# A change to a kernel

A Trainium2 kernel in raw Bass for eight cores. Each change is traced through the code before it is run; then its result is given, and at the end why.

## The inputs

From the reference program:

~~~python
D_MODEL = 1024
BATCH = 16
SEQ = 2048
DEPTH = 2
CHUNK = 64
N_MIXERS = 2
N_A = (DEPTH + 1) // 2
N_B = DEPTH // 2
CONV_W = 3
CONV_GROUPS = 16
HG_EXPAND = 128
HG_HEADS = D_MODEL // HG_EXPAND
HG_DV = D_MODEL // HG_HEADS
MEM_LEN = 256
X_HEADS = 4
X_HEAD_DIM = D_MODEL // X_HEADS
D_FF = ((8 * D_MODEL // 3 + 255) // 256) * 256
EPS = 1e-6
kernel_name = "hybrid_shortconv_hgrn2_memxattn"
def setup_inputs(seed: int = 0) -> dict:
    key = jax.random.key(seed)
    ks = jax.random.split(key, 24)
    d = D_MODEL
    def w(k, shape, fan_in):
        return jax.random.normal(k, shape, jnp.float32) * fan_in ** -0.5
    def gain(k, shape):
        return 1.0 + 0.02 * jax.random.normal(k, shape, jnp.float32)
    return {
        "x": jax.random.normal(ks[0], (BATCH, SEQ, d), jnp.float32),
        "mem": jax.random.normal(ks[1], (BATCH, MEM_LEN, d), jnp.float32),
        "norm_mix": gain(ks[2], (DEPTH, d)),
        "conv_w_in": w(ks[3], (N_A, d, 3 * d), d),
        "conv_w": w(ks[4], (N_A, CONV_W, d), CONV_W),
        "conv_w_out": w(ks[5], (N_A, d, d), d),
        "hgrn_w_in": w(ks[6], (N_B, d, 4 * d), d),
        "hgrn_w_out": w(ks[7], (N_B, d, d), d),
        "hgrn_norm": gain(ks[8], (N_B, d)),
        "hgrn_lb": 0.5 * jax.random.normal(ks[9], (DEPTH, d), jnp.float32),
        "norm_xattn": gain(ks[10], (DEPTH, d)),
        "norm_mem": gain(ks[11], (DEPTH, d)),
        "xattn_w_q": w(ks[12], (DEPTH, d, d), d),
        "xattn_w_kv": w(ks[13], (DEPTH, d, 2 * d), d),
        "xattn_w_o": w(ks[14], (DEPTH, d, d), d),
        "norm_ffn": gain(ks[15], (DEPTH, d)),
        "ffn_w_in": w(ks[16], (DEPTH, d, 2 * D_FF), d),
        "ffn_w_out": w(ks[17], (DEPTH, D_FF, d), D_FF),
        "final_norm": gain(ks[18], (d,)),
    }
~~~

## The kernel

This version passes the check below. Parts that the changes do not touch are left out, as marked.

~~~python
import numpy as np
from contextlib import ExitStack
import concourse.bass as bass
import concourse.mybir as mybir
from concourse.bass_utils import run_bass_kernel_spmd
F32 = mybir.dt.float32
BF16 = mybir.dt.bfloat16
U16 = mybir.dt.uint16
ALU = mybir.AluOpType
AF = mybir.ActivationFunctionType
AX = mybir.AxisListType
D = 1024
# ... lines 13 to 15 left out
NSLOT = 4
FFN_GROUPS = ((0, 8), (8, 8), (16, 6))
# ... lines 18 to 24 left out
        self.at = {}
# ... lines 26 to 32 left out
    def inc(self, name, key, by=1):
        self.count[name] = self.count.get(name, 0) + by
        self.at[(name, key)] = self.count[name]
        return self.sem(name), by
# ... lines 37 to 47 left out
    def wait_ge(self, name, key):
        v = self.led.value(name, key)
        if v > self.seen.get(name, 0):
            self.seen[name] = v
            self.e.wait_ge(self.led.sem(name), v)
def ffn_pairs(gi):
    f0, nf = FFN_GROUPS[gi]
# ... lines 55 to 74 left out
        for gi, (f0, nf) in enumerate(FFN_GROUPS):
# ... lines 76 to 83 left out
        for (wn, li, turned, r0, nkc, c0, ncol, dc) in blocks:
# ... lines 85 to 87 left out
CST_NAMES = ["g_mix0", "g_xa0", "g_mem0", "g_ffn0", "g_mix1", "g_xa1", "g_mem1", "g_ffn1",
             "g_fin", "gn", "cw0", "cw1", "cw2", "lb0", "lb1"]
CST_OFF = {n: 8 * i for i, n in enumerate(CST_NAMES)}
# ... lines 91 to 108 left out
def make_steps(NSEQ, NT):
    steps = []
    def add(kind, s, l, info, *uses):
# ... lines 112 to 119 stand in the diff
    def hat(l, k, cb):
        add("hat", 0, l, (k, cb), ("wqT" if k == "k" else "wo", l, cb // 4))
# ... lines 122 to 151 stand in the diff
            for i, (m, f) in enumerate(((4, kv), (5, kv), (6, hat), (7, hat))):
                for tt in range(NT):
                    conv(s, m, tt)
                    f(0, "k", 4 * (i % 2) + tt)
            for tt in range(NT):
# ... lines 157 to 213 stand in the diff
    steps = make_steps(NSEQ, NT)
    stream = []
    place = {}
# ... lines 217 to 229 left out
    xd = nc.dram_tensor("xT", [NSEQ, D, S], F32, kind="ExternalInput").ap()
    md = nc.dram_tensor("memT", [NSEQ, D, MEM], F32, kind="ExternalInput").ap()
    wpd = nc.dram_tensor("wp", [len(WEIGHTS), 128, 8 * 512], F32, kind="ExternalInput").ap()
    cstd = nc.dram_tensor("cst", [128, NCST], F32, kind="ExternalInput").ap()
    ctabd = nc.dram_tensor("ctab", [128, 256], F32, kind="ExternalInput").ap()
    od = nc.dram_tensor("outT", [NSEQ, D, S], F32, kind="ExternalOutput").ap()
    memd = nc.dram_tensor("memn1", [128, 8 * 512], BF16, kind="Internal").ap()
    hatd = nc.dram_tensor("hat", [2, 2, NSEQ, 2, 128, 8, 512], BF16, kind="Internal").ap()
    es = ExitStack()
    sb = lambda name, shape, dt: es.enter_context(nc.sbuf_tensor(name, shape, dt))
    xT = sb("xT_sb", [128, 8, S], F32)
# ... lines 241 to 247 stand in the diff
    maskb = sb("maskb", [128, 128], BF16)
    lbt = sb("lbt", [128, 32], F32)
    sml = sb("sml", [128, 48], F32)
    car = sb("car", [128, 16], F32)
    mid = sb("mid", [128, 8], F32)
    carry = sb("carry", [128, 4], F32)
    dl = sb("dl", [128, 8], F32)
    dco = sb("dco", [128, 16], F32)
    PS = es.enter_context(nc.psum_tensor("ps", [128, 8 * 512], F32))
    led = Ledger(nc, es, table)
    inc = led.inc
# ... lines 259 to 261 left out
    def wf(k0, n):
        return W[:, int(k0 * 256):int(k0 * 256) + n]
    def wb(k0, n):
        return W[:, int(k0 * 256):int(k0 * 256) + n // 2].bitcast(BF16)
    def cc(name, c):
        o = CST_OFF[name] + c
# ... lines 268 to 280 stand in the diff
        if l == 1 and c >= 8:
            return aT[:, 6 + (c - 8) // 4, ((c - 8) % 4) * 512:((c - 8) % 4) * 512 + 512]
        return wb(MEMN_AT[l], 4096)[:, c * 512 + m0:c * 512 + m0 + n]
    def memraw(c):
        return wf(8, 4096)[:, c * 512:(c + 1) * 512]
    def kvT(d, m0, n):
        return wb(8, 4096)[:, d * 512 + m0:d * 512 + m0 + n]
    def stage(l, n):
        return wb(16 + 4 * (n % STAGES[l]), 2048)
# ... lines 290 to 322 left out
        s, name, tt = key
# ... lines 324 to 330 left out
    def tensor_program(e):
        pe = Engine(e, led)
        ring = {"banks": list(range(8)), "n": 0, "freed": {}}
        def take(key, freed, b=None):
# ... lines 335 to 342 left out
        def piece(k):
            pe.wait_ge("slot%d" % (k % NSLOT), k)
            return slots[k % NSLOT]
        def norm_sums(key, b=None):
            ps = take(("nrm", key), ("nrm_ln", key), b)
            for c in range(8):
# ... lines 349 to 367 stand in the diff
            if l == 0:
                pe.wait_ge("nrm_h", ((0, "mem", 0, 0), 7))
            else:
                pe.wait_ge("mld", 0)
            ps = take(("pkv", l, kv, d), ("pkv%d" % (d % 2), (l, kv, d)))
            for kc in range(8):
                mm = e.matmul(ps, lhsT=slot[:, kc, j * 128:(j + 1) * 128], rhs=memn(l, kc), start=(kc == 0), stop=(kc == 7))
            mm.then_inc(*inc("pe_pkv", (l, kv, d)))
            return "pe_pkv", (l, kv, d)
        def fold(i, l, kv, cb):
            slot = piece(piece_no(i))
            c = cb % 4
            for h in range(4):
# ... lines 381 to 389 left out
                mm.then_inc(*inc("pe_hat", (l, kv, cb, h)))
            return "pe_hat", (l, kv, cb, 3)
        def out_tile(slot, s, l, name, p, nkc, tt):
            for mo in range(4):
                key = (s, l, name, p, tt, mo)
                ps = take(("out",) + key, ("o_x", key))
                for kc in range(nkc):
                    mm = e.matmul(ps, lhsT=slot[:, kc, mo * 128:(mo + 1) * 128], rhs=aT[:, kc, tsl(tt)],
                                  start=(kc == 0), stop=(kc == nkc - 1))
                mm.then_inc(*inc("pe_out", key))
        def out(i, s, l, info):
            name, p, nkc, tt = info
            slot = piece(piece_no(i))
            if name == "conv":
                pe.wait_ge("cv_a", (s, 7, tt))
            elif name == "xa":
                pe.wait_ge("sx_t", (s, l, 16 + 4 * tt + 3))
            else:
                pe.wait_ge("ff_a", (s, l, int(name[3:]), nkc - 1, tt))
            out_tile(slot, s, l, name, p, nkc, tt)
            return "pe_out", (s, l, name, p, tt, 3)
# ... lines 411 to 423 stand in the diff
            return "pe_ffn", (key, 1)
        def turn(s, l, i):
            key = (s, l, i)
            ps = take(("tp", key), ("sx_t", key)).bitcast(BF16)
            pe.wait_ge("sx_n", key)
            for q in range(4):
                mm = e.transpose(blk(ps, q), blk(expP[i % 8], q), identb[:])
            mm.then_inc(*inc("pe_tp", key))
        def scores(st, s, l):
# ... lines 433 to 445 stand in the diff
            led.ends[piece_no(st)] = ("pe_sc", (s, l, 15))
            led.ends[piece_no(st, 1)] = ("pe_sc", (s, l, 31))
        def turns(s, l):
            for i in range(27, 32):
                turn(s, l, i)
        def hgrn(k0, s):
            def project(j, sec, h):
                g, tt = j // 4, j % 4
                slot = piece(k0 + 2 * g + (0 if sec < 2 else 1))
# ... lines 455 to 465 stand in the diff
                        t0 = tt * 512 + (2 * h + x) * 128
                        for kc in range(8):
                            mm = e.matmul(ps[:, x * 256:(x + 1) * 256], lhsT=hT[:, kc, t0:t0 + 128], rhs=slot[:, kc, 256:512],
                                          start=(x == 0 and kc == 0), stop=(x == 1 and kc == 7))
                if h == 1:
                    mm.then_inc(*inc(name, (s, j)))
                    if tt == 3 and sec in (1, 3):
                        led.ends[k0 + 2 * g + sec // 2] = (name, (s, j))
# ... lines 474 to 480 left out
            def attend(n, h):
                ps = take(("A", s, n, h), ("d_m", (s, n, h)), 5 + h)
                pe.wait_ge("d_q", (s, n))
                for b in range(4):
                    c0 = (4 * h + b) * 128
                    mm = e.matmul(ps[:, b * 128 + 64:b * 128 + 128], lhsT=h_k2[:, c0:c0 + 128],
                                  rhs=h_q2[n % 2][:, c0 + 64:c0 + 128], start=(b == 0), stop=(b == 3))
                    if b == 0:
                        for x in range(4):
                            c1 = (4 * h + x) * 128
                            e.matmul(ps[0:64, x * 128:x * 128 + 64], lhsT=h_k2[:, c1:c1 + 64],
                                     rhs=h_q2[n % 2][:, c1:c1 + 64], start=False, stop=False)
                mm.then_inc(*inc("h_A", (s, n, h)))
# ... lines 494 to 507 left out
            def close(n):
# ... lines 509 to 518 left out
                        pe.wait_ge("p_Sd", (s, n, h, b))
                        mm = e.matmul(blk(ps, b), lhsT=blk(h_Sd, 4 * h + b), rhs=blk(h_q2[n % 2], 4 * h + b),
                                      start=False, stop=(b == 3))
# ... lines 522 to 540 stand in the diff
                    square_sums(j - 2)
                project(j, 3, 0)
                project(j, 3, 1)
# ... lines 544 to 551 left out
            attend(n, 0)
            attend(n, 1)
# ... lines 554 to 574 left out
        pe.wait_ge("setup", 0)
        for i, (kind, s, l, info, _) in enumerate(steps):
# ... lines 577 to 598 left out
    def scalar_program(e):
        act = Engine(e, led)
        chain = {}
        def norm_ready(key, c):
            s, name, tt = key
            if name == "mix0":
# ... lines 605 to 608 left out
            elif name == "mem":
                act.wait_ge("mem", 0)
            else:
                stage_of = {"xa0": (0, "conv"), "xa1": (1, "hgrn"), "ffn0": (0, "xa"), "ffn1": (1, "xa"),
# ... lines 613 to 636 stand in the diff
            e.activation(out=r, in_=r, func=AF.Exp, scale=-0.5).then_inc(*inc("nrm_r", key))
        state = {"conv": [], "ffn": []}
        def conv(s, m, tt):
            k = (s, m, tt)
            done = state["conv"]
            two = done[-2] if len(done) > 1 else None
            i = len(done) % 2
            done.append(k)
            vb, uz = vcar[i], wf(2 * i, 512)
            act.wait_ge("pe_conv", k + (2,))
            if two is not None:
                act.wait_ge("cv_a", two)
            e.activation(out=uz, in_=bank(bank_of(("conv",) + k + (2,))), func=AF.Copy).then_inc(*inc("cv_u", k))
            if tt > 0:
                act.wait_ge("cv_c", (s, m, tt - 1))
                e.activation(out=vb[:, 0:2], in_=car[:, 2 * m:2 * m + 2], func=AF.Copy).then_inc(*inc("cv_h", k))
            act.wait_ge("cv_v", k)
            e.activation(out=uz, in_=vb[:, 2:514], func=AF.Copy, scale=cc("cw2", m)).then_inc(*inc("cv_z2", k))
            if tt + 1 < NT:
                if tt > 0:
                    act.wait_ge("cv_h", k)
                e.activation(out=car[:, 2 * m:2 * m + 2], in_=vb[:, 512:514], func=AF.Copy).then_inc(*inc("cv_c", k))
# ... lines 659 to 662 left out
        def fold(l, kv, cb):
# ... lines 664 to 666 left out
            for h in (0, 2):
                act.wait_ge("pe_hat", (l, kv, cb, h))
                e.activation(out=hat_to(l, kv, n, h), in_=hat_from(l, kv, cb, h), func=AF.Copy,
                             scale=1.0 / 16.0 if kv == "k" else 1.0).then_inc(*inc("hat0", (l, kv, cb, h)))
        def ffn_in(s, l, info):
            gi, lc0, tt = info
            for l2 in range(2):
                key = (s, l, gi, lc0 + l2, tt)
                done = state["ffn"]
                act.wait_ge("pe_ffn", (key, 0))
                if len(done) >= 2:
                    act.wait_ge("ff_a", done[-2])
# ... lines 679 to 684 stand in the diff
                if i >= 8:
                    act.wait_ge("pe_tp", (s, l, i - 8))
                ps = bank(bank_of(("sc", key)))
                c0 = 6 * (i % 8)
                for hh in range(2):
# ... lines 690 to 697 stand in the diff
                if n >= 1:
                    act.wait_ge("d_k", (s, n - 1))
# ... lines 700 to 716 left out
            def logs(j):
                g = j // 4
                act.wait_ge("a_T", (s, j))
                for h in range(2):
                    c = 2 * g + h
                    last = e.activation(out=half(h_L, h), in_=half(hT_T, h), func=AF.Ln, scale=lbt[:, c:c + 1], bias=lbt[:, 8 + c:9 + c])
                last.then_inc(*inc("a_ln", (s, j)))
# ... lines 724 to 726 left out
            def roots(n):
# ... lines 728 to 730 left out
                e.activation(out=h_ri, in_=bank(4, 2), func=AF.Ln, bias=EPS, scale=1.0 / 128.0).then_inc(*inc("a_rl", (s, n)))
                act.wait_ge("a_rl", (s, n))
                e.activation(out=h_ri, in_=h_ri, func=AF.Exp, scale=-0.5).then_inc(*inc("a_r", (s, n)))
            def squares(n):
                act.wait_ge("h_O", (s, n))
                e.activation(out=h_o2, in_=bank(6, 2), func=AF.Square).then_inc(*inc("a_sq", (s, n)))
# ... lines 737 to 748 stand in the diff
                values(j)
                if j >= 1:
                    squares(j - 1)
            n = NU - 1
            exps(n)
# ... lines 754 to 768 stand in the diff
            elif kind == "kv":
                keys_values(l, *info)
# ... lines 771 to 779 stand in the diff
                scores(s, l)
            elif kind == "hgrn":
                hgrn(s)
    def vector_program(e):
        dve = Engine(e, led)
        def norm_apply(key, cs=range(8)):
            s, name, tt = key
            dst = xT if name == "fin" else hT
            dve.wait_ge("nrm_r", key)
            for c in cs:
                e.scalar_tensor_tensor(out=dst[:, c, tsl(tt)], in0=norm_src(key, c), scalar=cc(gname[name], c), in1=nrm_f(key),
                                       op0=ALU.mult, op1=ALU.mult).then_inc(*inc("nrm_h", (key, c)))
        def memory_apply(l, c0):
            key = (0, "mem", 0)
            dve.wait_ge("nrm_r", key)
            for c in range(c0, c0 + 4):
                e.scalar_tensor_tensor(out=memn(l, c + 8 * l), in0=memraw(c), scalar=cc("g_mem%d" % l, c), in1=nrm_f(key),
                                       op0=ALU.mult, op1=ALU.mult).then_inc(*inc("nrm_h", (key + (l,), c)))
        state = {"conv": []}
        def conv(s, m, tt):
            k = (s, m, tt)
            done = state["conv"]
            two = done[-2] if len(done) > 1 else None
            i = len(done) % 2
            done.append(k)
            vb, uz = vcar[i], wf(2 * i, 512)
            if two is not None:
                dve.wait_ge("cv_z2", two)
                if two[2] + 1 < NT:
                    dve.wait_ge("cv_c", two)
            if tt == 0:
                e.memset(vb[:, 0:2], 0.0).then_inc(*inc("cv_m", k))
            dve.wait_ge("pe_conv", k + (1,))
            dve.wait_ge("cv_u", k)
            e.tensor_tensor(out=vb[:, 2:514], in0=bank(bank_of(("conv",) + k + (1,))), in1=uz,
                            op=ALU.mult).then_inc(*inc("cv_v", k))
            dve.wait_ge("cv_z2", k)
            if tt == 0:
                dve.wait_ge("cv_m", k)
            else:
                dve.wait_ge("cv_h", k)
            e.scalar_tensor_tensor(out=uz, in0=vb[:, 1:513], scalar=cc("cw1", m), in1=uz, op0=ALU.mult,
                                   op1=ALU.add).then_inc(*inc("cv_z1", k))
            dve.wait_ge("cv_z1", k)
            e.scalar_tensor_tensor(out=uz, in0=vb[:, 0:512], scalar=cc("cw0", m), in1=uz, op0=ALU.mult,
                                   op1=ALU.add).then_inc(*inc("cv_z0", k))
            dve.wait_ge("cv_z0", k)
            dve.wait_ge("pe_conv", k + (0,))
            if s == 0 and m == 6:
                dve.wait_ge("mst", 0)
            e.tensor_tensor(out=aT[:, m, tsl(tt)], in0=bank(bank_of(("conv",) + k + (0,))), in1=uz,
                            op=ALU.mult).then_inc(*inc("cv_a", k))
# ... lines 832 to 835 left out
        def fold(l, kv, cb):
# ... lines 837 to 839 left out
            for h in (1, 3):
                dve.wait_ge("pe_hat", (l, kv, cb, h))
                e.tensor_scalar(out=hat_to(l, kv, n, h), in0=hat_from(l, kv, cb, h), scalar1=1.0 / 16.0 if kv == "k" else 1.0,
                                scalar2=None, op0=ALU.mult).then_inc(*inc("hat1", (l, kv, cb, h)))
        def add_tile(s, l, name, p, tt):
            for mo in range(4):
# ... lines 846 to 850 left out
                e.tensor_tensor(out=xT[:, ca, tsl(tt)], in0=bank(bank_of(("out",) + key)), in1=xT[:, ca, tsl(tt)],
                                op=ALU.add).then_inc(*inc("o_x", key))
        def ffn_in(s, l, info):
            gi, lc0, tt = info
            for l2 in range(2):
# ... lines 856 to 858 left out
                e.tensor_tensor(out=aT[:, lc0 + l2, tsl(tt)], in0=bank(bank_of(("ffn", key, 1))), in1=silu_buf[l2],
                                op=ALU.mult).then_inc(*inc("ff_a", key))
# ... lines 861 to 866 left out
        def scores(s, l):
# ... lines 868 to 874 left out
            def weigh(i):
                key = (s, l, i)
                c0 = 6 * (i % 8)
                dve.wait_ge("sx_e", key)
                e.reciprocal(out=sml[:, c0 + 4:c0 + 6], in_=sml[:, c0 + 2:c0 + 4]).then_inc(*inc("sx_r", key))
                dve.wait_ge("sx_r", key)
                for hh in range(2):
                    pr = expP[i % 8][:, hh * 256:(hh + 1) * 256]
                    last = e.tensor_scalar(out=pr, in0=pr, scalar1=sml[:, c0 + 4 + hh:c0 + 5 + hh], scalar2=None, op0=ALU.mult)
                last.then_inc(*inc("sx_n", key))
# ... lines 885 to 896 stand in the diff
        def hgrn(s):
            if s == 0:
                for n in range(12, 16):
                    dve.wait_ge("st%d" % (n % 4), (1, n))
            e.memset(wf(28, 512), 0.0).then_inc(*inc("d_z", s))
            mid4 = mid[:].rearrange("p (h b) -> p h b", h=2)
            dl4 = dl[:].rearrange("p (h b) -> p h b", h=2)
            def scan(j):
                tt = j % 4
                dve.wait_ge("a_ln", (s, j))
                for h in range(2):
                    last = e.tensor_tensor_scan(out=half(h_L, h), data0=onesw, data1=half(h_L, h), initial=0.0,
                                                op0=ALU.mult, op1=ALU.add)
                last.then_inc(*inc("d_sc", (s, j)))
# ... lines 911 to 919 left out
                e.tensor_tensor(out=carry[:, 2 * (j % 2):2 * (j % 2) + 2], in0=h_L[:, 511:1024:512], in1=mid4[:, :, 3], op=ALU.subtract).then_inc(*inc("d_car", (s, j)))
                dve.wait_ge("d_car", (s, j))
                L8 = h_L.rearrange("p (c t) -> p c t", c=8)
                e.tensor_tensor(out=L8, in0=L8, in1=mid[:].unsqueeze(2).to_broadcast([128, 8, 128]),
                                op=ALU.subtract).then_inc(*inc("d_an", (s, j)))
            def finish(n):
# ... lines 926 to 931 left out
                for h in range(2):
                    last = e.scalar_tensor_tensor(out=half(h_y, h), in0=bank(6 + h), scalar=cc("gn", 2 * g + h),
                                                  in1=aT[:, 2 * g + h, tsl(tt)], op0=ALU.mult, op1=ALU.mult)
                last.then_inc(*inc("d_y", (s, n)))
            def closing(n):
# ... lines 937 to 939 left out
                e.tensor_tensor(out=aT[:, 2 * g:2 * g + 2, tsl(tt)], in0=h_y.rearrange("p (h t) -> p h t", h=2),
                                in1=h_ri.rearrange("p (h t) -> p h t", h=2), op=ALU.mult).then_inc(*inc("d_f", (s, n)))
            def decay(n):
# ... lines 943 to 945 left out
                e.scalar_tensor_tensor(out=h_k2, in0=hT_T, scalar=1.0, in1=h_E, op0=ALU.subtract, op1=ALU.mult).then_inc(*inc("d_k", (s, n)))
                dve.wait_ge("a_eb", (s, n))
                dve.wait_ge("a_qs", (s, n))
                for h in range(2):
                    c = 2 * g + h
                    last = e.scalar_tensor_tensor(out=half(h_q2[n % 2], h), in0=half(h_qs, h), scalar=lbt[:, 16 + c:17 + c],
                                                  in1=half(h_L, h), op0=ALU.mult, op1=ALU.mult)
                last.then_inc(*inc("d_q", (s, n)))
# ... lines 954 to 965 left out
            def states(n):
# ... lines 967 to 969 left out
                for h in range(2):
                    dve.wait_ge("h_P", (s, n, h))
                    ps = bank(7 - h)
                    for b in range(4):
# ... lines 974 to 985 left out
                        e.scalar_tensor_tensor(out=u, in0=before, scalar=dco[:, dc:dc + 1], in1=blk(ps, b), op0=ALU.mult,
                                               op1=ALU.add).then_inc(*inc("d_U", (s, n, h, b)))
# ... lines 988 to 1014 left out
            norm_apply((s, "xa1", 0))
            closing(n)
            for tt in (2, 3):
                add_tile(s, 1, "hgrn", 0, tt)
# ... lines 1019 to 1037 stand in the diff
            elif kind == "kv":
                keys_values(l, *info)
            elif kind == "hat":
                fold(l, *info)
            elif kind == "memap":
# ... lines 1043 to 1048 stand in the diff
            elif kind == "ffn_in":
                ffn_in(s, l, info)
            elif kind == "scores":
                scores(s, l)
            elif kind == "turns":
                turns(s, l)
            elif kind == "hgrn":
                hgrn(s)
    def gpsimd_program(e):
        pool = Engine(e, led)
        state = {"issued": 0}
        def fetch(upto):
            while state["issued"] < min(upto, len(stream)):
                k = state["issued"]
                name = stream[k]
                slot = slots[k % NSLOT]
                if k >= NSLOT:
                    pool.wait_ge(*led.end_of(k - NSLOT))
                if name[0] in ("khat", "vhat"):
                    kv, l = name[0][0], name[2]
                    for x in range(STAGES[l]):
                        n = hat_no(kv, 8 - STAGES[l] + x)
                        pool.wait_ge("st%d" % (n % STAGES[l]), (l, n))
                    src = hatd[0 if kv == "k" else 1, name[2], name[1], name[3]]
                    dma = e.dma_start(out=slot[:], in_=src)
                elif name[0] == "cin":
                    src = wpd[WEIGHTS[name]].rearrange("p (a b) -> p a b", b=512)
                    dma = e.dma_start(out=slot[:, :, 0:384], in_=src[:, :, 0:384])
                else:
                    dma = e.dma_start(out=slot[:].rearrange("p a b -> p (a b)"), in_=wpd[WEIGHTS[name]])
                dma.then_inc(*inc("slot%d" % (k % NSLOT), k, 16))
                state["issued"] += 1
        def hgrn(k0, s):
            def decayed(n):
                tt = n % 4
                for b in range(4):
                    for h in range(2):
# ... lines 1086 to 1092 left out
                        e.tensor_scalar(out=blk(h_Sd, 4 * h + b), in0=blk(h_U, 4 * h + (b + 3) % 4), scalar1=dco[:, dc:dc + 1],
                                        scalar2=None, op0=ALU.mult).then_inc(*inc("p_Sd", (s, n, h, b)))
            for j in range(NU + 1):
                if j % 4 == 0:
# ... lines 1097 to 1104 stand in the diff
            for k in sorted(ends_at.get(i, [])):
                fetch(k + 1 + NSLOT)
    def sync_program(e):
        sp = Engine(e, led)
        def load_x(s, tt):
            for cp in range(4):
                e.dma_start(out=xT[:, 2 * cp:2 * cp + 2, tsl(tt)],
                            in_=xd[s, cp * 256:(cp + 1) * 256, tsl(tt)].rearrange("(c p) t -> p c t", p=128)).then_inc(*inc("xi%d_%d" % (tt, cp), s, 16))
        def store_hat(l, kv, cb):
            n = hat_no(kv, cb)
            sp.wait_ge("hat0", (l, kv, cb, 2))
            sp.wait_ge("hat1", (l, kv, cb, 3))
            st = "st%d" % (n % STAGES[l])
            if kv == "k":
                for s in range(NSEQ):
                    e.dma_start(out=hatd[0, l, s, :, :, cb, :].rearrange("g p m -> p g m"),
                                in_=stage(l, n)[:, s * 1024:(s + 1) * 1024].rearrange("p (g m) -> p g m", g=2)).then_inc(*inc(st, (l, n), 16))
            else:
                p, c = cb // 4, cb % 4
# ... lines 1124 to 1132 stand in the diff
        for kind, s, l, info, _ in steps:
            if kind == "memap" and (l, info) == (1, (4,)):
                sp.wait_ge("nrm_h", ((0, "mem", 0, 1), 7))
                e.dma_start(out=memd, in_=aT[:, 6:8, :].rearrange("p a t -> p (a t)")).then_inc(*inc("mst", 0, 16))
            elif kind == "hat":
                store_hat(l, *info)
            elif kind == "nsum" and s == 0 and info == ("ffn0", NT - 1):
                sp.wait_ge("mst", 0)
                sp.wait_ge("cv_a", (0, 7, NT - 1))
                e.dma_start(out=wb(MEMN_AT[1], 4096), in_=memd).then_inc(*inc("mld", 0, 16))
            elif kind == "nsum" and info == ("ffn1", NT - 1) and s + 1 < NSEQ:
                sp.wait_ge("nrm_h", ((s, "ffn1", NT - 1), 7))
                for tt in range(2):
                    e.dma_start(out=wf(16 * tt, 4096).rearrange("p (c t) -> p c t", c=8),
# ... lines 1147 to 1158 stand in the diff
            sp.wait_ge("out%d" % tt, (NSEQ - 1, 3))
    with nc.Block() as block:
# ... lines 1161 to 1167 left out
def build_program(S, NSEQ):
    _, counted = emit(None, S, NSEQ)
    return emit(counted, S, NSEQ)[0]
_CACHE = {}
def kernel(**inputs):
# ... lines 1173 to 1181 left out
    cst = pack_consts(inputs)
# ... lines 1183 to 1192 left out
~~~

## The check

Each version is built for the chip and then run in the instruction-level simulator with its race detector on. The run must end, and the outputs must be finite and agree with the reference within bounds. A version can fail by a data race, a semaphore race, a deadlock, NaN or inf, wrong values, a read of memory that it has not written, or a refusal by the build. The simulator fills memory that was never written with NaN and refuses most reads of bytes that still belong to an earlier tile.

## Change 1, to the kernel above

~~~diff
--- before.py
+++ after.py
@@ -112,8 +112,9 @@
         steps.append((kind, s, l, info, [(s, u) for u in uses]))
     def conv(s, m, tt):
         add("conv", s, 0, (m, tt), ("cin", m))
-    def norm(s, name, tt, l=0):
-        add("nsq", s, l, (name, tt))
+    def squares(s, l, name, tt, c0=0, c1=8):
+        add("nsq", s, l, (name, tt, c0, c1))
+    def sums(s, l, name, tt):
         add("nsum", s, l, (name, tt))
     def kv(l, k, d):
         add("kv", 0, l, (k, d), ("w" + k, l, d // 4))
@@ -122,30 +123,46 @@
     def out(s, l, name, p, nkc, tt):
         w = {"conv": ("cout", p), "xa": ("vhat", s, l, p)}.get(name) or ("fo", l, int(name[3:]), p)
         add("out", s, l, (name, p, nkc, tt), w)
-    def closing_out(s, l, name, nkc, hook, filler, last):
+    def closing_out(s, l, name, nkc, hook, first=None, ahead=False):
         for tt in range(NT):
+            out(s, l, name, 0, nkc, tt)
+            if tt == 0 and first is not None:
+                add(first, s, l, None)
+            if tt:
+                sums(s, l, hook, tt - 1)
+            early = ahead and tt in (1, 2)
+            if early:
+                squares(s + 1, 0, "mix0", tt - 1)
+            else:
+                squares(s, l, hook, tt, 0, 4)
             out(s, l, name, 1, nkc, tt)
-            for f in filler[2 * tt:2 * tt + 2]:
-                f()
-            if tt:
-                add("nsum", s, l, (hook, tt - 1))
-            add("nsq", s, l, (hook, tt))
-        if last:
-            add("nsum", s, l, (hook, NT - 1))
+            if early:
+                sums(s + 1, 0, "mix0", tt - 1)
+            squares(s, l, hook, tt, 0 if early else 4, 8)
     for s in range(NSEQ):
         if s == 0:
-            norm(s, "mix0", 0)
+            squares(s, 0, "mix0", 0)
+            sums(s, 0, "mix0", 0)
             conv(s, 0, 0)
-            norm(s, "mix0", 1)
-            for m, tt in ((0, 1), (1, 0), (1, 1)):
-                conv(s, m, tt)
-            norm(s, "mix0", 2)
-            for m, tt in ((0, 2), (1, 2), (2, 0), (2, 1), (2, 2)):
-                conv(s, m, tt)
-            norm(s, "mix0", 3)
-            for m, tt in ((0, 3), (1, 3), (2, 3)):
-                conv(s, m, tt)
-            norm(s, "mem", 0)
+            conv(s, 1, 0)
+            squares(s, 0, "mix0", 1)
+            sums(s, 0, "mix0", 1)
+            conv(s, 0, 1)
+            squares(s, 0, "mix0", 2)
+            conv(s, 1, 1)
+            sums(s, 0, "mix0", 2)
+            conv(s, 2, 0)
+            conv(s, 0, 2)
+            conv(s, 1, 2)
+            squares(s, 0, "mix0", 3)
+            conv(s, 2, 1)
+            sums(s, 0, "mix0", 3)
+            conv(s, 2, 2)
+            conv(s, 0, 3)
+            conv(s, 1, 3)
+            squares(s, 0, "mem", 0)
+            conv(s, 2, 3)
+            sums(s, 0, "mem", 0)
             for tt in range(NT):
                 conv(s, 3, tt)
                 add("memap", s, tt // 2, (4 * (tt % 2),))
@@ -157,57 +174,61 @@
                 out(s, 0, "conv", 0, 8, tt)
                 kv(0, "v", 2 * tt)
                 kv(0, "v", 2 * tt + 1)
-            closing_out(s, 0, "conv", 8, "xa0", [lambda cb=cb: hat(0, "v", cb) for cb in range(8)], False)
+            for tt in range(NT):
+                out(s, 0, "conv", 1, 8, tt)
+                hat(0, "v", 2 * tt)
+                hat(0, "v", 2 * tt + 1)
+                if tt:
+                    sums(s, 0, "xa0", tt - 1)
+                squares(s, 0, "xa0", tt)
         else:
-            for m in range(4):
-                for tt in range(2):
-                    conv(s, m, tt)
-                    if m == 0 and tt == 0:
-                        add("nsum", s - 1, 1, ("fin", NT - 1))
-            norm(s, "mix0", 2)
+            conv(s, 0, 0)
+            sums(s - 1, 1, "fin", NT - 1)
+            for m, tt in ((0, 1), (1, 0), (1, 1)):
+                conv(s, m, tt)
+            squares(s, 0, "mix0", 2)
+            conv(s, 2, 0)
+            sums(s, 0, "mix0", 2)
+            conv(s, 2, 1)
+            conv(s, 3, 0)
+            squares(s, 0, "mix0", 3)
+            conv(s, 3, 1)
             conv(s, 0, 2)
-            conv(s, 1, 2)
-            add("nsq", s, 0, ("mix0", 3))
-            conv(s, 2, 2)
-            add("nsum", s, 0, ("mix0", 3))
-            conv(s, 3, 2)
+            sums(s, 0, "mix0", 3)
+            for m in range(1, 4):
+                conv(s, m, 2)
             for m in range(4):
                 conv(s, m, 3)
             for m in range(4, 8):
                 for tt in range(NT):
                     conv(s, m, tt)
-            for tt in range(NT):
-                out(s, 0, "conv", 0, 8, tt)
-            closing_out(s, 0, "conv", 8, "xa0", [], False)
+            closing_out(s, 0, "conv", 8, "xa0")
         for l in range(2):
             if l == 1:
                 add("hgrn", s, 1, None, *([(n, g) for g in range(4) for n in ("hA", "hB")] + [("hout", 0), ("hout", 1)]))
             add("scores", s, l, None, ("khat", s, l, 0), ("khat", s, l, 1))
-            for tt in range(NT):
-                out(s, l, "xa", 0, 8, tt)
-                if tt == 0:
-                    add("turns", s, l, None)
-            closing_out(s, l, "xa", 8, "ffn%d" % l, [], False)
+            closing_out(s, l, "xa", 8, "ffn%d" % l, first="turns")
             for gi, (f0, nf) in enumerate(FFN_GROUPS):
                 for lc, q in enumerate(ffn_pairs(gi)):
                     for tt in range(NT):
                         add("ffn_in", s, l, (gi, 2 * lc, tt), ("fi", l, q))
                         if q == 0 and tt == 0:
-                            add("nsum", s, l, ("ffn%d" % l, NT - 1))
+                            sums(s, l, "ffn%d" % l, NT - 1)
+                        if (s, l, q, tt) == (0, 0, 0, 1):
+                            add("lb", 0, 0, None)
                     if s == 0 and l == 0 and q < 8:
                         for x in range(4):
                             (kv if q % 4 < 2 else hat)(1, "kv"[q // 4], 4 * (q % 2) + x)
                 name = "ffn%d" % gi
-                ahead = gi == 2 and l == 1 and s + 1 < NSEQ
-                for tt in range(NT):
-                    out(s, l, name, 0, nf, tt)
-                    if ahead and tt % 2:
-                        norm(s + 1, "mix0", tt // 2)
                 if gi < 2:
-                    for tt in range(NT):
-                        out(s, l, name, 1, nf, tt)
+                    for p in range(2):
+                        for tt in range(NT):
+                            out(s, l, name, p, nf, tt)
+                elif l == 0:
+                    closing_out(s, l, name, nf, "mix1")
                 else:
-                    closing_out(s, l, name, nf, "mix1" if l == 0 else "fin", [], l == 1 and s + 1 == NSEQ)
+                    closing_out(s, l, name, nf, "fin", ahead=s + 1 < NSEQ)
+    sums(NSEQ - 1, 1, "fin", NT - 1)
     return steps
 def emit(table, S, NSEQ):
     NT = S // 512
@@ -241,7 +262,7 @@
     hT = sb("hT_sb", [128, 8, S], BF16)
     aT = sb("aT_sb", [128, 8, S], BF16)
     slots = [sb("slot%d" % i, [128, 8, 512], BF16) for i in range(NSLOT)]
-    W = sb("work", [128, 46 * 256], F32)
+    W = sb("work", [128, 46 * 256 + 16], F32)
     cst = sb("cst_sb", [128, NCST], F32)
     identb = sb("identb", [128, 128], BF16)
     onesb = sb("onesb", [128, 128], BF16)
@@ -268,13 +289,18 @@
         return cst[:, o:o + 1]
     def tsl(tt):
         return slice(tt * 512, (tt + 1) * 512)
-    def nrm_at(key):
-        return (8, 12, 4) if key[1] == "xa1" and key[2] < NT - 1 else (36, 40, 6)
+    def nrm_early(key):
+        return key[1] == "xa1" and key[2] < NT - 1
+    def nrm_f_at(key):
+        return (8 if nrm_early(key) else 36.0625) + 2 * (key[2] % 2)
+    def nrm_q_at(key, c):
+        if nrm_early(key):
+            return 12 + c % 4
+        return 40.0625 + c if c < 6 else (22 if key[1] in ("ffn0", "ffn1") else 34.0625) + c - 6
     def nrm_f(key):
-        return wf(nrm_at(key)[0] + 2 * (key[2] % 2), 512)
+        return wf(nrm_f_at(key), 512)
     def nrm_q(key, c):
-        a = nrm_at(key)
-        return wb(a[1] + c % a[2], 512)
+        return wb(nrm_q_at(key, c), 512)
     MEMN_AT = (24, 0)
     STAGES = (2, 4)
     def memn(l, c, m0=0, n=512):
@@ -349,19 +375,19 @@
                 pe.wait_ge("nrm_sq", (key, c))
                 e.matmul(ps, lhsT=onesb[:], rhs=nrm_q(key, c), start=(c == 0),
                          stop=(c == 7)).then_inc(*inc("nrm_mm", (key, c)))
-        def h_ready(s, ph, tt):
-            pe.wait_ge("nrm_h", ((s, ph, tt), 7))
+        def h_ready(s, ph, tt, kc):
+            pe.wait_ge("nrm_h", ((s, ph, tt), kc))
         def conv(i, s, m, tt):
             slot = piece(piece_no(i))
-            h_ready(s, "mix0", tt)
-            for sec in range(3):
+            for sec in (2, 1, 0):
                 freed = [("cv_a", (s, m, tt)), ("cv_v", (s, m, tt)), ("cv_u", (s, m, tt))][sec]
                 ps = take(("conv", s, m, tt, sec), freed)
                 for kc in range(8):
+                    h_ready(s, "mix0", tt, kc)
                     mm = e.matmul(ps, lhsT=slot[:, kc, sec * 128:(sec + 1) * 128], rhs=hT[:, kc, tsl(tt)],
                                   start=(kc == 0), stop=(kc == 7))
                 mm.then_inc(*inc("pe_conv", (s, m, tt, sec)))
-            return "pe_conv", (s, m, tt, 2)
+            return "pe_conv", (s, m, tt, 0)
         def keys_values(i, l, kv, d):
             slot = piece(piece_no(i))
             j = d % 4
@@ -411,13 +437,13 @@
         def ffn_in(i, s, l, info):
             gi, lc0, tt = info
             slot = piece(piece_no(i))
-            h_ready(s, "ffn%d" % l, tt)
             for l2 in range(2):
                 key = (s, l, gi, lc0 + l2, tt)
                 for ab in range(2):
                     ps = take(("ffn", key, ab), ("ff_s" if ab == 0 else "ff_a", key))
                     co = ab * 256 + l2 * 128
                     for kc in range(8):
+                        h_ready(s, "ffn%d" % l, tt, kc)
                         mm = e.matmul(ps, lhsT=slot[:, kc, co:co + 128], rhs=hT[:, kc, tsl(tt)],
                                       start=(kc == 0), stop=(kc == 7))
                     mm.then_inc(*inc("pe_ffn", (key, ab)))
@@ -433,13 +459,13 @@
             for i in range(32):
                 key = (s, l, i)
                 slot = piece(piece_no(st, i // 16))
-                h_ready(s, "xa%d" % l, (i % 16) // 4)
                 ps = take(("sc", key), ("sx_e", key))
                 i0 = (i % 16) * 128
                 for kc in range(8):
+                    h_ready(s, "xa%d" % l, (i % 16) // 4, kc)
                     mm = e.matmul(ps, lhsT=hT[:, kc, i0:i0 + 128], rhs=slot[:, kc, :], start=(kc == 0), stop=(kc == 7))
                 mm.then_inc(*inc("pe_sc", key))
-                if i == 2:
+                if i == 1:
                     norm_sums((s, "xa%d" % l, NT - 1))
                 if i >= 5:
                     turn(s, l, i - 5)
@@ -455,11 +481,10 @@
                 b = (0, 2, 0, 2)[sec] + h
                 name = ("h_f", "h_q", "h_g", "h_v")[sec]
                 ps = take((name, s, j, h), (("a_T", "a_qs", "a_og", "a_v")[sec], (s, j)), b)
-                if sec == 0 and h == 0:
-                    h_ready(s, "mix1", tt)
                 if sec < 3:
                     co = (0, 256, 0)[sec] + h * 128
                     for kc in range(8):
+                        h_ready(s, "mix1", tt, kc)
                         mm = e.matmul(ps, lhsT=slot[:, kc, co:co + 128], rhs=hT[:, kc, tsl(tt)], start=(kc == 0), stop=(kc == 7))
                 else:
                     for x in range(2):
@@ -522,19 +547,19 @@
                 mm.then_inc(*inc("h_O", (s, n)))
             for j in range(NU):
                 project(j, 0, 0)
+                if j == 0:
+                    norm_sums((s, "mix1", NT - 1), 4)
                 project(j, 0, 1)
                 project(j, 1, 0)
                 project(j, 1, 1)
                 if j >= 1:
                     turn_k(j - 1)
                     attend(j - 1, 0)
-                    attend(j - 1, 1)
                 project(j, 2, 0)
                 if j >= 1:
+                    attend(j - 1, 1)
                     outer(j - 1, 0)
                 project(j, 2, 1)
-                if j == 0:
-                    norm_sums((s, "mix1", NT - 1), 4)
                 if j >= 1:
                     outer(j - 1, 1)
                 if j >= 2:
@@ -613,24 +638,21 @@
                             "mix1": (0, "ffn2"), "fin": (1, "ffn2")}[name]
                 act.wait_ge("o_x", (s,) + stage_of + (c // 4, tt, c % 4))
         def norm_squares(key, cs):
-            at = nrm_at(key)
             if key[1] == "xa1" and key[2] == NT - 1:
                 act.wait_ge("d_f", (key[0], NU - 1))
             for c in cs:
                 norm_ready(key, c)
-                if (at[1], c % at[2]) in chain:
-                    act.wait_ge(*chain[(at[1], c % at[2])])
-                chain[(at[1], c % at[2])] = ("nrm_mm", (key, c))
+                at = nrm_q_at(key, c)
+                if at in chain:
+                    act.wait_ge(*chain[at])
+                chain[at] = ("nrm_mm", (key, c))
                 e.activation(out=nrm_q(key, c), in_=norm_src(key, c), func=AF.Square).then_inc(*inc("nrm_sq", (key, c)))
-        def norm_begin(key):
-            norm_squares(key, range(nrm_at(key)[2]))
-        def norm_end(key):
-            at = nrm_at(key)
-            norm_squares(key, range(at[2], 8))
+        def norm_root(key):
             act.wait_ge("nrm_mm", (key, 7))
-            if (at[0], key[2] % 2) in chain:
-                act.wait_ge(*chain[(at[0], key[2] % 2)])
-            chain[(at[0], key[2] % 2)] = ("nrm_h", ((0, "mem", 0, 1) if key[1] == "mem" else key, 7))
+            at = nrm_f_at(key)
+            if at in chain:
+                act.wait_ge(*chain[at])
+            chain[at] = ("nrm_h", ((0, "mem", 0, 1) if key[1] == "mem" else key, 7))
             r = nrm_f(key)
             e.activation(out=r, in_=bank(bank_of(("nrm", key))), func=AF.Ln, bias=EPS, scale=1.0 / D).then_inc(*inc("nrm_ln", key))
             act.wait_ge("nrm_ln", key)
@@ -679,6 +701,7 @@
                 done.append(key)
                 e.activation(out=silu_buf[l2], in_=bank(bank_of(("ffn", key, 0))), func=AF.Silu).then_inc(*inc("ff_s", key))
         def scores(s, l):
+            norm_root((s, "xa%d" % l, NT - 1))
             for i in range(32):
                 key = (s, l, i)
                 act.wait_ge("sx_m", key)
@@ -690,8 +713,6 @@
                     last = e.activation(out=expP[i % 8][:, hh * 256:(hh + 1) * 256], in_=ps[:, hh * 256:(hh + 1) * 256], func=AF.Exp,
                                         bias=sml[:, c0 + hh:c0 + hh + 1], accum_out=sml[:, c0 + 2 + hh:c0 + 3 + hh])
                 last.then_inc(*inc("sx_e", key))
-                if i == 0:
-                    norm_end((s, "xa%d" % l, NT - 1))
         def hgrn(s):
             def exps(n):
                 act.wait_ge("d_an", (s, n))
@@ -737,12 +758,11 @@
             if s == 0:
                 for n in range(12, 16):
                     act.wait_ge("st%d" % (n % 4), (1, n))
+            norm_root((s, "mix1", NT - 1))
             for j in range(NU):
                 if j >= 1:
                     exps(j - 1)
                 gates(j)
-                if j == 0:
-                    norm_end((s, "mix1", NT - 1))
                 logs(j)
                 if j >= 2:
                     roots(j - 2)
@@ -754,15 +774,15 @@
             roots(n - 1)
             squares(n)
             act.wait_ge("d_q", (s, n))
-            norm_begin((s, "xa1", 0))
-            norm_end((s, "xa1", 0))
+            norm_squares((s, "xa1", 0), range(8))
+            norm_root((s, "xa1", 0))
             roots(n)
             for tt in range(1, NT - 1):
-                norm_begin((s, "xa1", tt))
-                norm_end((s, "xa1", tt))
-            norm_begin((s, "xa1", NT - 1))
-        act.wait_ge("lb_d", 0)
-        e.activation(out=lbt[:, 16:24], in_=lbt[:, 24:32], func=AF.Sigmoid).then_inc(*inc("lb_s", 0))
+                norm_squares((s, "xa1", tt), range(8))
+                norm_root((s, "xa1", tt))
+            norm_squares((s, "xa1", NT - 1), range(8))
+        act.wait_ge("setup", 0)
+        e.activation(out=lbt[:, 0:8], in_=onesb[:, 0:8], func=AF.Ln)
         for kind, s, l, info, _ in steps:
             if kind == "conv":
                 conv(s, *info)
@@ -771,9 +791,12 @@
             elif kind == "hat":
                 fold(l, *info)
             elif kind == "nsq":
-                norm_begin((s,) + info)
+                norm_squares((s,) + info[:2], range(info[2], info[3]))
             elif kind == "nsum":
-                norm_end((s,) + info)
+                norm_root((s,) + info)
+            elif kind == "lb":
+                act.wait_ge("lb_d", 0)
+                e.activation(out=lbt[:, 16:24], in_=lbt[:, 24:32], func=AF.Sigmoid).then_inc(*inc("lb_s", 0))
             elif kind == "ffn_in":
                 ffn_in(s, l, info)
             elif kind == "scores":
@@ -885,12 +908,12 @@
             for i in range(33):
                 if i < 32:
                     top(i)
+                if 1 <= i < 9:
+                    norm_apply((s, "xa%d" % l, NT - 1), (i - 1,))
                 if i >= 1:
                     weigh(i - 1)
                 if i >= 6:
                     place_turned(s, l, i - 6)
-                if 2 <= i < 10:
-                    norm_apply((s, "xa%d" % l, NT - 1), (i - 2,))
         def turns(s, l):
             for i in range(27, 32):
                 place_turned(s, l, i)
@@ -1019,19 +1042,21 @@
                 add_tile(s, 1, "hgrn", 1, tt)
                 norm_apply((s, "xa1", tt - 1))
         onesw = onesb[:, 0:1].to_broadcast([128, 512])
-        dve.wait_ge("cst1", 0)
-        e.tensor_copy(out=identb[:], in_=wf(0, 128))
-        e.tensor_copy(out=maskb[:], in_=wf(0.5, 128))
         e.memset(dl[:], 0.0)
         e.memset(onesb[:], 1.0).then_inc(*inc("setup", 0))
         dve.wait_ge("cst0", 0)
-        o0, o1 = CST_OFF["lb0"], CST_OFF["lb1"]
-        e.tensor_tensor(out=lbt[:, 24:32], in0=cst[:, o0:o0 + 8], in1=cst[:, o1:o1 + 8], op=ALU.subtract).then_inc(*inc("lb_d", 0))
-        dve.wait_ge("lb_s", 0)
-        e.tensor_scalar(out=lbt[:, 0:8], in0=lbt[:, 16:24], scalar1=0.5, scalar2=None, op0=ALU.mult)
-        e.tensor_scalar(out=lbt[:, 8:16], in0=lbt[:, 16:24], scalar1=-0.5, scalar2=1.0, op0=ALU.mult, op1=ALU.add).then_inc(*inc("lb_1", 0))
-        dve.wait_ge("lb_1", 0)
-        e.tensor_scalar(out=lbt[:, 16:24], in0=lbt[:, 16:24], scalar1=-0.5, scalar2=None, op0=ALU.mult).then_inc(*inc("lb_2", 0))
+        def tables():
+            dve.wait_ge("cst1", 0)
+            e.tensor_copy(out=identb[:], in_=wf(28, 128))
+            e.tensor_copy(out=maskb[:], in_=wf(28.5, 128))
+        def bounds():
+            o0, o1 = CST_OFF["lb0"], CST_OFF["lb1"]
+            e.tensor_tensor(out=lbt[:, 24:32], in0=cst[:, o0:o0 + 8], in1=cst[:, o1:o1 + 8], op=ALU.subtract).then_inc(*inc("lb_d", 0))
+            dve.wait_ge("lb_s", 0)
+            e.tensor_scalar(out=lbt[:, 0:8], in0=lbt[:, 16:24], scalar1=0.5, scalar2=None, op0=ALU.mult)
+            e.tensor_scalar(out=lbt[:, 8:16], in0=lbt[:, 16:24], scalar1=-0.5, scalar2=1.0, op0=ALU.mult, op1=ALU.add).then_inc(*inc("lb_1", 0))
+            dve.wait_ge("lb_1", 0)
+            e.tensor_scalar(out=lbt[:, 16:24], in0=lbt[:, 16:24], scalar1=-0.5, scalar2=None, op0=ALU.mult).then_inc(*inc("lb_2", 0))
         for kind, s, l, info, _ in steps:
             if kind == "conv":
                 conv(s, *info)
@@ -1043,6 +1068,10 @@
                 memory_apply(l, *info)
             elif kind == "nsum" and info[0] != "mem":
                 norm_apply((s,) + info)
+                if (s,) + info == (0, "mix0", 0):
+                    tables()
+            elif kind == "lb":
+                bounds()
             elif kind == "out":
                 name, p, _, tt = info
                 add_tile(s, l, name, p, tt)
@@ -1097,8 +1126,13 @@
                     fetch(k0 + j // 2 + NSLOT)
                 if j >= 1:
                     decayed(j - 1)
-        pool.wait_ge("setup", 0)
-        fetch(NSLOT)
+        fetch(1)
+        pool.wait_ge("xi0_3", 0)
+        fetch(2)
+        pool.wait_ge("xi2_3", 0)
+        fetch(3)
+        pool.wait_ge("xi3_3", 0)
+        fetch(4)
         for i, (kind, s, _, _, _) in enumerate(steps):
             if kind == "hgrn":
                 hgrn(piece_no(i), s)
@@ -1124,9 +1158,14 @@
                 dst = hatd[1, l, c // 2, p].rearrange("p (h x) m -> p h x m", x=2)[:, :, c % 2, :]
                 e.dma_start(out=dst, in_=stage(l, n).rearrange("p (h m) -> p h m", h=4)).then_inc(*inc(st, (l, n), 16))
         e.dma_start(out=cst[:], in_=cstd).then_inc(*inc("cst0", 0, 16))
-        e.dma_start(out=wf(0, 256), in_=ctabd).then_inc(*inc("cst1", 0, 16))
-        for tt in range(NT):
-            load_x(0, tt)
+        load_x(0, 0)
+        e.dma_start(out=wf(28, 256), in_=ctabd).then_inc(*inc("cst1", 0, 16))
+        sp.wait_ge("slot1", 1)
+        load_x(0, 1)
+        load_x(0, 2)
+        sp.wait_ge("slot2", 2)
+        load_x(0, 3)
+        sp.wait_ge("slot3", 3)
         for s in range(NSEQ):
             e.dma_start(out=wf(8, 4096).rearrange("p (c m) -> p c m", c=8)[:, :, s * MEM:(s + 1) * MEM],
                         in_=md[s].rearrange("(c p) m -> p c m", p=128)).then_inc(*inc("mem", 0, 16))
@@ -1147,12 +1186,15 @@
                                 in_=xd[s + 1, :, tsl(tt)].rearrange("(c p) t -> p c t", p=128)).then_inc(*inc("xs%d" % tt, s + 1, 16))
             elif kind == "nsum" and info[0] == "fin":
                 tt = info[1]
+                if tt == NT - 1 and s + 1 < NSEQ:
+                    sp.wait_ge("out%d" % (tt - 1), (s, 3))
+                    load_x(s + 1, tt - 1)
                 for cp in range(4):
                     sp.wait_ge("nrm_h", ((s, "fin", tt), 2 * cp + 1))
                     e.dma_start(out=od[s, cp * 256:(cp + 1) * 256, tsl(tt)].rearrange("(c p) t -> p c t", p=128),
                                 in_=xT[:, 2 * cp:2 * cp + 2, tsl(tt)]).then_inc(*inc("out%d" % tt, (s, cp), 16))
                 if tt == NT - 1 and s + 1 < NSEQ:
-                    for t2 in (2, 3, 0, 1):
+                    for t2 in (3, 0, 1):
                         sp.wait_ge("out%d" % t2, (s, 3))
                         load_x(s + 1, t2)
         for tt in range(NT):
~~~

### Trace

1. Hunks in order.
- Schedule: `nsq` carries a chunk range; `closing_out` interleaves p=0 and p=1; new kind `lb`.
- W grows by 16 floats.
- Norm buffers: f at 36.0625 or 38.0625; q has eight places, with c=6,7 at 34.0625, or at 22 for ffn.
- PE: `h_ready` per kc, conv sections 2,1,0, `norm_sums` earlier in scores and hgrn, `attend(j-1, 1)` later.
- ACT: `norm_squares`/`norm_root`, a warm-up Ln into `lbt[:, 0:8]`, Sigmoid moved to `lb`.
- DVE: `norm_apply` one step earlier in scores; `tables()` from W unit 28; `bounds()` at `lb`.
- Pool and SP: staggered start; `load_x(s+1, 2)` ahead of the fin tile 3 store.

2. Space, with S=2048 and two sequences per core. xT takes 65536 bytes, hT 32768, aT 32768, slots 32768 and W 47168, which is 211008. identb, onesb and maskb take 768; lbt 128; sml 192; car, mid, carry, dl and dco about 208; cst at least 480. The total is about 212784, against roughly 208 KiB = 212992 usable, as the Trainium skill's SBUF page gives it. NCST and small allocations of the builder are not printed. The fit is tight but holds on the printed numbers.

3. Unit arithmetic. A 512-wide F32 is 2 units and a 512-wide bf16 is 1. f occupies 36.0625–38.0625 and 38.0625–40.0625; q c=0..5 occupies 40.0625–46.0625, exactly the end of W; c=6,7 occupies 34.0625–36.0625. All products with 256 are whole, for example 8720 and 9232. No view leaves W.

4. Who else uses 34.0625–36.0625? The placement of `vcar`, `silu_buf`, `expP` and the h_ buffers is left out. The orderings can still be tested.
- Hgrn start: mix1 tile 3 squares are still unread. ACT now begins with `norm_root((s, "mix1", NT - 1))`, whose `nrm_mm` 7 wait precedes `gates(0)`. PE reaches `norm_sums` after `project(0,0,0)`, so there is no cycle.
- Hgrn end: xa1 tile 3 squares wait `d_f` of the last unit.
- Scores: `norm_root` runs before the first Exp.
- ffn2 closing: fin squares at tt=0 wait `o_x` for p=0, which DVE issues after its last `ff_a`, before any mix0 square of the next sample.
- Conv: `vcar` lives alongside mix0 and fin squares, and its address is unseen. One 514-element F32 row from unit 32 fits below 34.0625, but that is only consistent, not proved.

5. Units 22 and 23 for ffn. The c=6,7 squares wait `o_x` of xa p=1, and its matmuls follow the `turns` transposes on PE, so `expP` is finished wherever it lies. Stage 1 (units 20–24) was being stored by DMA; each vhat fetch waits `st0` and `st1` (all four for l=1), and the xa output depends on that fetch. The later hat stage writes wait `pe_hat`, after the `nrm_mm` matmuls. The next x load to W waits `nrm_h((s, "ffn1", 3), 7)`. Closed.

6. Reuse chains. Each q has its own address key and waits `nrm_mm` of its last user. In an early tt=1 the order is fin 0 sums, mix0 0 squares, p=1 out, mix0 0 sums, fin 1 squares; every wait refers to PE work already in program order. f is guarded by `nrm_h`. For early xa1, c=4 waits `nrm_mm` of c=0, and PE consumes per c, so a range of eight does not block.

7. Does scores deadlock? PE issues score 0, score 1, then `norm_sums`. ACT waits for that, writes `nrm_r`, then serves Exp 0, whose `sx_m` came from DVE `top(0)`. DVE at i=1 runs `top(1)`, applies chunk 0, then `weigh(0)`. At i=8 it applies chunk 7 after `top(8)`; PE needs that chunk only at score 12. PE's `turn(i-5)` at i=8 needs `sx_n` 3, produced at DVE i=4. No cycle.

8. Hgrn order. `attend(j-1, 1)` now follows `project(j, 2, 0)`, which needs bank 0 freed by `a_T(j)`. ACT reaches that after `exps(j-1)`; its operand hT_T is needed until `d_k(j-1)`, which precedes the masks. `outer(j-1, 0)` already depended on that projection. Bank 6 for attend 1 is still taken before outer 1. The unseen gate lines leave a little doubt, but no cycle shows.

9. Conv order 2,1,0. ACT waits section 2, DVE section 1 then 0; `pe_conv` counts rise in that order, and the return key is the last section, so the slot is released only after all reads. `nrm_h` is incremented per chunk by DVE alone, and the per-kc waits need exactly chunk kc. Accumulation flags are unchanged.

10. Does the earlier `setup` increment expose `identb` or `maskb`? It now covers dl and onesb only. `tables()` runs after the first mix0 apply; PE's transposes wait `sx_n` or later DVE results, behind it in DVE order. maskb is read in hgrn, after many round trips through other engines. Source unit 28 is overwritten only by the much later `memory_apply` on DVE. Closed.

11. The warm-up Ln reads onesb after `setup` and writes zeros to `lbt[:, 0:8]` without an increment. DVE's write there waits `lb_s`, set by a later ACT instruction; the Trainium skill's PSUM page calls the ScalarE queue strict FIFO. ACT's first cst read, `cw2`, is behind `cv_v`, which DVE signals after waiting `cst0`. At `lb`, ACT waits `lb_d` and DVE waits `lb_s`, with both programs past the same ffn_in. Hgrn reads follow many `o_x` waits. Closed.

12. Start-up. Pool: piece 0, wait xi0_3, piece 1, wait xi2_3, piece 2, wait xi3_3, piece 3. SP: x0, ctab, wait slot1, x1 and x2, wait slot2, x3, wait slot3, mem. Each wait points to the other queue's earlier item, so nothing cycles. Dropping Pool's `setup` wait is harmless, as slots have no earlier writer.

13. `load_x(s+1, 2)` waits `out2` at (s,3), the full count of its four stores, so xT tile 2 is free. The later list 3,0,1 loads the others once each.

14. Interleaved outputs hold two weight pieces together, within four slots; releases stay in stream order.

15. Nothing in the printed lines breaks an order or a value. The riskiest access is the new q pair at 34.0625, closed at hgrn by the leading `norm_root` and elsewhere by `o_x` and `d_f`; its conv neighbour and the tight SBUF total rest partly on unseen lines. The forecast is a pass.

Verdict before the run: it passes the check (chance of passing: 80 in 100).

### Result

The version passed the check. It also gave the right result on a Trainium2 chip.

## Why change 1 passed

A near version deadlocked:

~~~text
DeadlockException: Deadlock detected!
simulate(): machine quiescent with 5 timeline(s) still parked — deadlock:
  Core 0: PE waits for PL, PL waits for PE.
  Core 0: PE is stuck at I-1474 (EventSemaphore, just before kernel.py:409): s_slot0 (Sem103) is 64 and must be >= 80. PL I-33240 (DMACopy, kernel.py:1102) would add 16, but comes 1 instruction after I-33239, where PL is stuck; 30 more instructions would add to it.
  Core 0: PL is stuck at I-33239 (EventSemaphore, just before kernel.py:1102): s_pe_out (Sem119) is 20 and must be >= 28. PE I-1524 (Matmult, kernel.py:418) would add 1, but comes 50 instructions after I-1474, where PE is stuck; 619 more instructions would add to it.
[cut]
~~~

From that version to this one:

~~~diff
--- before.py
+++ after.py
@@ -124,11 +124,9 @@
         w = {"conv": ("cout", p), "xa": ("vhat", s, l, p)}.get(name) or ("fo", l, int(name[3:]), p)
         add("out", s, l, (name, p, nkc, tt), w)
-    def closing_out(s, l, name, nkc, hook, filler=(), first=None, ahead=False):
+    def closing_out(s, l, name, nkc, hook, first=None, ahead=False):
         for tt in range(NT):
             out(s, l, name, 0, nkc, tt)
             if tt == 0 and first is not None:
                 add(first, s, l, None)
-            for f in filler[4 * tt:4 * tt + 2]:
-                f()
             if tt:
                 sums(s, l, hook, tt - 1)
@@ -139,6 +137,4 @@
                 squares(s, l, hook, tt, 0, 4)
             out(s, l, name, 1, nkc, tt)
-            for f in filler[4 * tt + 2:4 * tt + 4]:
-                f()
             if early:
                 sums(s + 1, 0, "mix0", tt - 1)
@@ -175,6 +171,15 @@
                     conv(s, m, tt)
                     f(0, "k", 4 * (i % 2) + tt)
-            closing_out(s, 0, "conv", 8, "xa0", [lambda d=d: kv(0, "v", d) for d in range(8)]
-                        + [lambda cb=cb: hat(0, "v", cb) for cb in range(8)])
+            for tt in range(NT):
+                out(s, 0, "conv", 0, 8, tt)
+                kv(0, "v", 2 * tt)
+                kv(0, "v", 2 * tt + 1)
+            for tt in range(NT):
+                out(s, 0, "conv", 1, 8, tt)
+                hat(0, "v", 2 * tt)
+                hat(0, "v", 2 * tt + 1)
+                if tt:
+                    sums(s, 0, "xa0", tt - 1)
+                squares(s, 0, "xa0", tt)
         else:
             conv(s, 0, 0)
~~~

The easiest place to break was the order of weight pieces in the first sample's conv output. The rule comes from the code: `fetch` waits `led.end_of(k - NSLOT)` before loading piece k, with `NSLOT = 4`.

The printed steps first use eight `cin` pieces, two for `kv` and two for `hat`, so `cout` 0 is piece 12. In this version the loop runs all four `out(s, 0, "conv", 0, 8, tt)` with `kv(0, "v", 2 * tt)`. That makes `wv` 0 and 1 pieces 13 and 14, `cout` 1 piece 15 and `wo` 0 piece 16. Piece 12 is finished before the first `hat(0, "v", ...)`.

The near version passed these as `filler` to `closing_out`. There `cout` 1 is piece 14 and `wv` 1 is piece 15, and `wo` 0, piece 16, is wanted at tt=2, after three p=0 and two p=1 tiles: 5 × 4 = 20 `pe_out` counts. Piece 12 ends with p=0 at tt=3, the seventh tile: 28. The message shows exactly that: `s_pe_out` is 20 and must be >= 28, and `s_slot0` is 64 and must be >= 80, which is piece 16, the fifth load of slot 0. The near version on a chip: not run.

The trace in hindsight. The forecast was right, but the deciding risk got one line, step 14, without walking the pieces.
- Step 14, "releases stay in stream order": true inside `closing_out`, false in the first sample's conv loops. There `wv` 0 (piece 13) is finished after tt=1, while `cout` 0 (piece 12) lasts to tt=3.
- Step 10, "overwritten only by the much later `memory_apply`": `e.memset(wf(28, 512), 0.0)`, the `wf(16 * tt, 4096)` load and stage 3 also write there, all later.

The `vcar` placement (step 4), the gate lines (step 8) and the SBUF total (step 2) rested on left-out lines; the pass shows no fault there.

To carry over. When a change reorders steps that draw weights from a ring of NSLOT slots, list the pieces in order of first use, and check that piece k - NSLOT has its last use before piece k is first needed in PE's program order.
